# A change to a kernel

A Trainium2 kernel in raw Bass. Each change is traced through the code before it is run; then its result is given, and at the end why.

## The inputs

From the reference program:

~~~python
D_MODEL = 1024
BATCH = 1
SEQ = 512
DEPTH = 1
N_MEM = 256
D_MIX = D_MODEL
HEAD_DIM = 64
RET_WIDTH = D_MIX // 2
RWKV_WIDTH = D_MIX - RET_WIDTH
RET_HEADS = RET_WIDTH // HEAD_DIM
RWKV_HEADS = RWKV_WIDTH // HEAD_DIM
RET_CHUNK = 128
ROPE_BASE = 10000.0
DECAY_LORA = 64
AAA_LORA = 64
GATE_LORA = 160
RET_PROJ = 4 * RET_WIDTH
RWKV_PROJ = 3 * RWKV_WIDTH + DECAY_LORA + AAA_LORA + GATE_LORA
D_IN_PROJ = RET_PROJ + RWKV_PROJ
XATTN_HEADS = 4
XATTN_HEAD_DIM = D_MODEL // XATTN_HEADS
D_FF = 4 * D_MODEL
RMS_EPS = 1e-6
GN_EPS_RET = 1e-5
GN_EPS_RWKV = 64e-5
N_MIXERS = 4
N_HEADS_TOTAL = D_MODEL // HEAD_DIM
HPM = N_HEADS_TOTAL // N_MIXERS
GW = HPM * HEAD_DIM
MIX_WIDTH = GW * N_MIXERS
DIFF_QK_DIM = HEAD_DIM // 2
D_FF_2 = 2816
CONV_WIDTH = 3
NUM_BUCKETS = 32
MAX_EXACT = NUM_BUCKETS // 2
MAX_DISTANCE = 128
N_BIAS_HEADS = 2 * HPM
Q_BLOCK = 128
CMP_LEN = 32
CMP_STRIDE = 16
SEL_LEN = 64
N_SEL = 16
WINDOW = 512
FORCED_SCORE = 1.0e4
NEG = -1.0e30
EPS = 1e-6
def setup_inputs(seed=0):
    out = dict(first_inputs(seed))
    for name, value in second_inputs(seed + 1).items():
        if name != "x":
            out[name + "_2"] = value
    return out
def setup_inputs(seed=0):
    import zlib
    import numpy as np
    out = dict(_drawn_inputs(seed))
    spreads = {}
    factors = {'ret_gn_w': 2.909,
     'ret_gn_b': 6.914,
     'rwkv_w_up': 8.0,
     'rwkv_a0': 3.73,
     'rwkv_a_up': 3.728,
     'rwkv_k_k': 3.344,
     'rwkv_k_a': 2.977,
     'rwkv_gn_w': 3.242,
     'rwkv_gn_b': 8.0,
     'norm_xattn': 8.0,
     'norm_mem': 7.541,
     'norm_mix_g_2': 8.0,
     'norm_ffn_g_2': 8.0,
     'diff_qnorm_g_2': 8.0,
     'diff_knorm_g_2': 8.0,
     'diff_lambda_2': 24.256,
     'diff_subln_g_2': 41.865,
     'fox_qnorm_g_2': 8.0,
     'fox_knorm_g_2': 8.0,
     'fox_b_f_2': 36.571,
     'nsa_qnorm_g_2': 8.0,
     'nsa_knorm_g_2': 8.0,
     'ffn_conv_b_2': 23.691,
     'nsa_pe_2': 3.518}
    for name, (base, spread) in spreads.items():
        noise = np.random.default_rng([zlib.crc32(name.encode()), seed]).standard_normal(out[name].shape)
        drawn = base * np.exp(spread * noise) if base else spread * noise
        out[name] = __import__('jax').numpy.asarray(drawn.astype(out[name].dtype))
    for name, factor in factors.items():
        out[name] = (out[name] * factor).astype(out[name].dtype)
    return out
~~~

## The kernel

This version passes the check below. Parts that the changes do not touch are left out, as marked.

~~~python
from contextlib import ExitStack
import numpy as np
import concourse.bass as bass
from concourse import mybir
from concourse.alu_op_type import AluOpType as ALU
F32 = mybir.dt.float32
F32R = mybir.dt.float32r
I32 = mybir.dt.int32
ACT = mybir.ActivationFunctionType
AX = mybir.AxisListType
P = 128
S = 512
D = 1024
NT = S // P
KT = D // P
M = 256
HD = 64
C = 64
NC = S // C
# ... lines 20 to 101 left out
class Side:
# ... lines 103 to 105 left out
    def count(self, sem, n=1):
        self.seen[sem.name] = self.seen.get(sem.name, 0) + n
        return self.seen[sem.name]
    def skip(self, sem, n=1):
        self.count(sem, n)
# ... lines 111 to 113 left out
def build_program(nc, A, out):
    ctx = ExitStack()
    with ctx:
# ... lines 117 to 119 left out
        def sem(name):
            if name not in sems:
                sems[name] = ctx.enter_context(nc.semaphore(name))
            return sems[name]
# ... lines 124 to 128 left out
        X = sb("X", NT, D)
# ... lines 130 to 147 left out
        small = sb("small", 768)
        modc = sb("modulation_cols", 64)
        ps = ctx.enter_context(nc.psum_tensor("ps", [P, 8, 512], F32))
# ... lines 151 to 162 left out
        def col(name, i=0):
            o = ROWS[name][0] + i
            return pcols[:, o:o + 1]
# ... lines 166 to 168 left out
        ident, sum64, sum32, swap, ones = (cst(n) for n in ("ident", "sum64", "sum32", "swap", "ones"))
        EPS6, EPS_RET, EPS_RWKV, ONE, HALF_PI = (eps[:, i:i + 1] for i in range(5))
        MINUS_HALF = eps[:, 8:12]
        stage_sem = sem("stage_end")
        act_order, dve_order = sem("act_order"), sem("dve_order")
# ... lines 174 to 176 left out
        MOD_ACC = view(17408, 512)
# ... lines 178 to 213 left out
        def lay_stream(products, banks_of):
# ... lines 215 to 235 left out
            for n, ch in enumerate(flat):
# ... lines 237 to 252 left out
                elif ch["pieces"]:
# ... lines 254 to 261 left out
        def fill(steps, n):
            for _ in range(n):
                next(steps, None)
# ... lines 265 to 321 left out
        def evac_steps(side, me, chunks):
            for ch in chunks:
# ... lines 324 to 331 left out
                for b in ch["blocks"]:
# ... lines 333 to 337 left out
                    elif b["last"] and b["other"]:
                        b["other"](side, bank_free[b["owner"]], b["free"])
                    yield
        def add_modulation(v, ch):
            v.wait_ge(w_landed[ch["raw_slot"]], ch["landed"])
            w = cut(slot_of(ch), ch)
            for k in range(ch["nk"]):
                kt = ch["k0"] + k
                if k:
                    v.wait_ge(dve_order, v.count(dve_order))
                elif kt:
                    v.wait_ge(mod_used, ch["scaled"] - 1)
                done = mod_used if k == ch["nk"] - 1 else dve_order
                if kt == 0:
                    nc.vector.tensor_scalar(MOD_ACC, w[:, k], C_ACT[:, kt:kt + 1], None, ALU.mult).then_inc(done, 1)
                else:
                    nc.vector.scalar_tensor_tensor(out=MOD_ACC, in0=w[:, k], scalar=C_ACT[:, kt:kt + 1],
                                                   in1=MOD_ACC, op0=ALU.mult, op1=ALU.add).then_inc(done, 1)
        def stream_weights(sp):
            for ch in STREAM:
# ... lines 358 to 362 left out
                o, dst = 0, cut(slot_of(ch), ch)
                for src in ch["pieces"]:
                    sp.dma_start(dst[:, :, o:o + src.shape[2]], src).then_inc(w_landed[ch["raw_slot"]], 16)
                    o += src.shape[2]
        def act_copy_to(dst):
            return lambda side, src, free, value: nc.scalar.copy(dst, src).then_inc(free, 1)
        def dve_copy_to(dst):
            return lambda side, src, free, value: nc.vector.tensor_copy(dst, src).then_inc(free, 1)
        def copy_to(owner, dst):
            return act_copy_to(dst) if owner == "act" else dve_copy_to(dst)
        def add_to(dst):
            return lambda side, src, free, value: nc.vector.tensor_tensor(dst, dst, src, ALU.add).then_inc(free, 1)
# ... lines 375 to 380 left out
        def rows_of_params():
            pieces_ = []
            for name, (at, n) in ROWS.items():
# ... lines 384 to 388 left out
                elif name == "fox_b_f_2":
                    pieces = [(prow[r:r + 1, t, 0:4], src)]
                elif name in ("diff_qnorm_g_2", "diff_knorm_g_2"):
                    pieces = [(prow[r:r + 1, t, 32 * j:32 * j + 32], src) for j in range(4)]
                elif name in ("diff_subln_g_2", "fox_qnorm_g_2", "fox_knorm_g_2", "nsa_qnorm_g_2"):
                    pieces = [(prow[r:r + 1, t, 64 * j:64 * j + 64], src) for j in range(2)]
                elif name == "nsa_knorm_g_2":
                    pieces = [(prow[r:r + 3, t, 64 * j:64 * j + 64], src[0]) for j in range(2)]
                elif name == "rwkv_r_k":
                    pieces = [(prow[r:r + n, t, :], src[0].rearrange("(n a) d -> n (a d)", a=2))]
                elif name == "ffn_conv_w_2":
                    pieces = [(prow[r:r + n, t, :], src.rearrange("l c o (n p) -> (l c o n) p", p=P))]
                elif name == "norm_final":
# ... lines 402 to 407 left out
        def load_params_act(a):
            nc.scalar.preload_act_table_set(SILU_SET)
            a.eng.dma_start(SIN.bitcast(I32), A["positions"].to_broadcast([P, S])).then_inc(pos_loaded, 16)
# ... lines 411 to 414 left out
            for dst, src in param_pieces[0::2]:
                a.eng.dma_start(dst, src).then_inc(param_rows, 16)
# ... lines 417 to 419 left out
        def load_params_sp(sp):
            sp.dma_start(X[:, :, :], A["x"].rearrange("a (t p) d -> p (a t) d", p=P)).then_inc(x_loaded, 16)
            sp.dma_start(consts[:, :], A["consts1"]).then_inc(const_loaded, 16)
            sp.wait_ge(params_zero, 1)
            for dst, src in param_pieces[1::2]:
                sp.dma_start(dst, src).then_inc(param_rows, 16)
# ... lines 426 to 474 left out
        def norm_act(a, src, nt, gain, high, low, shift=None):
            w = nt * P
            for t in range(nt // 2):
                ins = nc.scalar.activation(HS[:, t, :], src[:, t, :], ACT.Square, accum_out=stat[:, t:t + 1])
            ins.then_inc(squares_by_act, 1)
            for k in range(KT):
# ... lines 481 to 483 left out
                else:
                    a.wait_ge(turned, a.count(turned))
                    ins = nc.scalar.activation(high[:, k, 0:w], ps[:, k, 0:w], ACT.Copy, scale=gain(k))
                ins.then_inc(norm_high, 1)
            if shift:
                a.skip(turned, KT)
        def norm_dve(v, src, nt, gain, high, low, shift=None):
# ... lines 491 to 500 left out
            def shifted(k):
                v.wait_ge(turned, v.count(turned))
                nc.vector.tensor_scalar(XS[:, k, 0:w], ps[:, k, 0:w], gain(k), shift(k), ALU.mult,
# ... lines 504 to 507 left out
            for k in range(KT):
# ... lines 509 to 515 left out
                else:
                    nc.vector.scalar_tensor_tensor(out=low[:, k, 0:w], in0=ps[:, k, 0:w], scalar=gain(k),
                                                   in1=high[:, k, 0:w].bitcast(F32), op0=ALU.mult,
                                                   op1=ALU.subtract).then_inc(norm_low, 1)
            if not shift:
                v.skip(turned, KT)
        def norm_pe(pe, src, nt, gain, high, low, shift=None):
# ... lines 523 to 542 left out
        VR = view(6144, 4, S)
        RW = view(8192, 15, S)
        COS, SIN = view(15872, S), view(16384, S)
        RAW = view(16896, 2, S)
        W_IN = A["w_in"][0]
# ... lines 548 to 550 left out
        def shift_tokens(tile, m):
            n = SHIFTED[tile] - 1
            raw = RAW[0:m, n % 2, :]
            def evac(a, src, free, value):
# ... lines 555 to 557 left out
                elif n == 0:
                    a.wait_ge(rotated, 8)
                nc.scalar.activation(raw, src, ACT.Copy, scale=col("rwkv_mu", tile)[0:m]).then_inc(free, 1)
# ... lines 561 to 577 left out
        def plain(dst):
            return dict(evac=act_copy_to(dst))
        w_in = [two_tiles(c0 + f * P, [plain(dst[:, f + i, :]) for i in range(2)])
                for c0, dst in ((0, QT), (512, KTt)) for f in (0, 2)]
        w_in += [chunk(W_IN, 1024 + c, 1280 + c, [
            by_token(0, 256, h_rows(t), "act", act_copy_to(VR[:, t, c:c + 256])) for t in range(NT)]) for c in (0, 256)]
        w_in += [two_tiles(1536 + f * P, [plain(GT[:, f + i, :]) for i in range(2)]) for f in (0, 2)]
        w_in += [two_tiles(2048 + f * P, [shift_tokens(f + i, P) for i in range(2)]) for f in SHIFT_ORDER[0:14:2]]
        w_in.append(two_tiles(3840, [shift_tokens(14, 32)], (32,)))
        def kept_by_act(side, chunks, n):
            side.wait_ge(bank_free["act"], chunks[n]["blocks"][-1]["free"])
# ... lines 589 to 623 left out
        def swap_pe(pe, q_or_k):
            kept_by_act(pe, w_in, 2 * q_or_k + 1)
# ... lines 626 to 636 left out
        def rotate_pool(g):
            for n in range(8):
                if n % 4 == 0:
                    kept_by_act(g, w_in, 2 * (n // 4) + 1)
                if n >= 2:
                    g.wait_ge(rotated, n - 1)
                nc.gpsimd.tensor_tensor(RAW[:, n % 2, :], rot_tile(n), COS, ALU.mult).then_inc(rot_cos, 1)
        silu_g = sem("silu_g")
        DECAY = yT[:, :, :]
        YR, GD, GSQ = QT, KTt, VR
        SCO = view(17920, 3, 1024).rearrange("p s (e q) -> p s e q", e=2)
# ... lines 648 to 655 stand in the diff
                if s == 0:
                    pe.wait_ge(rotated, 8)
                w = S - kt * P
                for e in range(2):
                    n, b = 2 * s + e, slice(64 * e, 64 * e + 64)
                    if n >= 4:
                        pe.wait_ge(ret_decayed, n - 3)
                    nc.tensor.matmul(ps[:, 2 + n % 4, 0:w], KTt[b, p_, kt * P:(kt + 1) * P],
                                     QT[b, p_, kt * P:S], start=True, stop=True).then_inc(ret_scores, 1)
# ... lines 665 to 672 stand in the diff
                for e in range(2):
                    h = 2 * p_ + e
                    last = nc.tensor.matmul(ps[64 * e:64 * e + 64, 6 + p_ % 2, kt * P:S],
# ... lines 676 to 681 stand in the diff
            if s == 0:
                v.wait_ge(front_loaded, 48)
            if s >= 3:
                v.wait_ge(ret_pv, s - 2)
            for e in range(2):
                n = 2 * s + e
                v.wait_ge(ret_scores, n + 1)
                nc.vector.tensor_tensor(SCO[:, s % 3, e, 0:w], ps[:, 2 + n % 4, 0:w],
                                        DECAY[:, 2 * p_ + e, 0:w], ALU.mult).then_inc(ret_decayed, 1)
# ... lines 691 to 722 stand in the diff
                nc.scalar.activation(GSQ[:, f, :], ps[:, 2 + f, :], ACT.Ln, bias=EPS_RET,
                                     scale=1.0 / HD).then_inc(act_order, 1)
            nc.scalar.preload_act_table_set(EXP_SET)
            for f in range(4):
# ... lines 727 to 743 stand in the diff
                a.wait_ge(gn_var, a.count(gn_var))
                nc.scalar.activation(SQ[:, f, :], ps[:, 4 + f, :], ACT.Ln, bias=eps_col,
                                     scale=1.0 / HD).then_inc(act_order, 1)
            for f in range(4):
                a.wait_ge(act_order, a.count(act_order))
# ... lines 749 to 761 stand in the diff
        SIG, CUM, KSC, AA = view(0, 4, S), view(2048, 4, S), view(4096, 4, S), view(6144, 4, S)
        AT, BT, KKS, BON = view(17920, 4, S), yT[:, 4:8, :], yT[:, 4:8, :], hT2[:, 0:4, :]
        RESET, BON_IN = view(19968, S), view(19968, 2, S)
        T1, W_, WI, T2 = SIG, KSC, CUM, AT
        RT, KTW, VT = RW[:, 0:4, :], RW[:, 4:8, :], RW[:, 8:12, :]
        WUP, GUP0, GUP1 = small[:, 0:512], hT2[:, 4, :], hT2[:, 5, :]
# ... lines 768 to 774 left out
        def lora_w_pe(pe):
            pe.wait_ge(front_loaded, 48)
            pe.wait_ge(lora_in, 1)
            pe.wait_ge(gn_rstd, 4)
# ... lines 779 to 786 left out
        def lora_act(a):
# ... lines 788 to 790 left out
            for f in range(4):
                a.wait_ge(lora_w, f + 1)
                nc.scalar.activation(SIG[:, f, :], ps[:, 2 + f, :], ACT.Sigmoid, bias=col("rwkv_w0", f)).then_inc(sig_w, 1)
        def rate_act(a):
            for f in range(4):
                a.wait_ge(lora_a, f + 1)
                nc.scalar.activation(AA[:, f, :], ps[:, (6, 7, 2, 3)[f], :], ACT.Sigmoid,
                                     bias=col("rwkv_a0", f)).then_inc(sig_a, 1)
            for f in range(4):
                a.wait_ge(sig_a, f + 1)
                nc.scalar.activation(KSC[:, f, :], AA[:, f, :], ACT.Identity, scale=col("rwkv_k_a", f),
                                     bias=ONE_MINUS_KA[:, f:f + 1]).then_inc(key_scale, 1)
        def keys_act(a, f):
            a.wait_ge(shift_added, SHIFTED[4 + f])
            nc.scalar.activation(KKS[:, f, :], KTW[:, f, :], ACT.Square, scale=col("rwkv_k_k", f)).then_inc(kk_squared, 1)
            nc.scalar.activation(T2[:, f, :], KTW[:, f, :], ACT.Copy, scale=col("rwkv_k_k", f)).then_inc(kk_scaled, 1)
        def kk_pe(pe):
            pe.wait_ge(sig_w, 4)
            pe.wait_ge(sig_a, 4)
            for f in range(4):
                pe.wait_ge(kk_squared, f + 1)
                nc.tensor.matmul(ps[:, 2 + f, :], sum64, KKS[:, f, :], start=True, stop=True).then_inc(kk_sum, 1)
# ... lines 813 to 837 left out
        def keys_dve(v, f):
            v.wait_ge(key_scale, f + 1)
            v.wait_ge(kk_scaled, f + 1)
            nc.vector.tensor_tensor(KTW[:, f, :], KTW[:, f, :], KSC[:, f, :], ALU.mult).then_inc(key_scaled, 1)
# ... lines 842 to 845 left out
        def removal_dve(v, f):
# ... lines 847 to 851 left out
            nc.vector.scalar_tensor_tensor(out=AT[:, f, :], in0=T2[:, f, :], scalar=-1.0, in1=T1[:, f, :],
# ... lines 853 to 856 left out
        def receptance_dve(v, f):
# ... lines 858 to 861 left out
            nc.vector.scalar_tensor_tensor(out=BON_IN[:, f % 2, :], in0=RT[:, f, :], scalar=col("rwkv_r_k", f),
                                           in1=KTW[:, f, :], op0=ALU.mult, op1=ALU.mult).then_inc(bonus_in, 1)
# ... lines 864 to 868 left out
            nc.vector.tensor_tensor(KTW[:, f, :], KTW[:, f, :], WI[:, f, :], ALU.mult)
        def bonus_pe(pe, f):
            pe.wait_ge(kk_floor, 4)
            pe.wait_ge(bonus_in, f + 1)
            nc.tensor.matmul(ps[:, 2 + f, :], sum64, BON_IN[:, f % 2, :], start=True, stop=True).then_inc(bonus_sum, 1)
        def bonus_dve(v, f):
            v.wait_ge(bonus_sum, f + 1)
            v.wait_ge(shift_added, SHIFTED[8 + f])
            v.wait_ge(acc_done, w_in[-1]["blocks"][-1]["acc"])
            nc.vector.tensor_tensor(BON[:, f, :], ps[:, 2 + f, :], VT[:, f, :], ALU.mult)
        def front1_pe(pe):
            dense = product_steps(pe, w_in, 2)
            fill(dense, 10)
            swap_pe(pe, 0)
            fill(dense, 8)
            swap_pe(pe, 1)
            fill(dense, 5)
            for s in range(18):
# ... lines 887 to 895 stand in the diff
            lora_a_pe(pe, 0)
            lora_a_pe(pe, 1)
            fill(dense, 1)
            lora_a_pe(pe, 2)
# ... lines 900 to 907 left out
            pe.skip(gn_squared, 4)
        def front1_act(a):
            dense = evac_steps(a, "act", w_in)
# ... lines 911 to 917 left out
            kept_by_act(a, w_in, 7)
# ... lines 919 to 938 left out
                fill(dense, 1)
                decays_act(a, f)
            fill(dense, 62)
            nc.scalar.preload_act_table_set(SIGMOID_SET)
# ... lines 943 to 949 stand in the diff
            fill(dense, 10)
            for n in range(4):
                rotate_dve(v, n)
                fill(dense, 2)
# ... lines 954 to 966 stand in the diff
            fill(dense, 5)
            keys_dve(v, 0)
            keys_dve(v, 1)
            fill(dense, 2)
# ... lines 971 to 975 left out
                fill(dense, 1)
                removal_dve(v, f)
                fill(dense, 1)
                receptance_dve(v, f)
# ... lines 980 to 987 stand in the diff
        MT, XM, ML, YM, XT = (pairs_view(o) for o in (0, 2048, 4096, 6144, 15872))
        inv_gram, inv_kept, inv_masked, inv_y, inv_y_kept, inv_xt, inv_x = (sem("inv_" + n) for n in (
            "gram", "kept", "masked", "y", "y_kept", "xt_sum", "x_sum"))
        def bank_pair(n):
            return ps[:, n, :].rearrange("p (c t) -> p c t", c=NC)
        def over_chunks(mask):
            return cst(mask).rearrange("p (o t) -> p o t", o=1).to_broadcast([P, NC, 64])
        def chunk_products(bank, lhsT, rhs, u):
            for c in range(NC):
# ... lines 997 to 1001 left out
        def of_cols(t):
            return lambda b, u, c: t[b, u, c * C:(c + 1) * C]
        def of_pairs(t):
            return lambda b, u, c: t[b, u, c, :]
        def invert_pe(pe):
            for u in range(NPAIR):
                chunk_products(u, of_cols(BT), of_cols(AT), u).then_inc(inv_gram, 1)
                chunk_products(4 + u, of_cols(AT), of_cols(BT), u).then_inc(inv_gram, 1)
# ... lines 1010 to 1018 left out
        def invert_act(a):
            a.eng.dma_start(GUP0, A["rwkv_g_up"][0, 0:P]).then_inc(gate_up_loaded, 16)
            a.eng.dma_start(GUP1[0:32], A["rwkv_g_up"][0, P:P + 32]).then_inc(gate_up_loaded, 16)
            for u in range(NPAIR):
                a.wait_ge(inv_gram, a.count(inv_gram))
                nc.scalar.copy(MT[:, u], bank_pair(u)).then_inc(inv_kept, 1)
                a.skip(inv_gram)
            for lv in range(1, 6):
                for u in range(NPAIR):
                    a.wait_ge(inv_y, a.count(inv_y))
                    nc.scalar.copy(YM[:, u], bank_pair(u)).then_inc(inv_y_kept, 1)
        def invert_dve(v):
            for u in range(NPAIR):
                v.wait_ge(inv_gram, v.count(inv_gram))
                v.wait_ge(inv_kept, v.count(inv_kept))
                nc.vector.tensor_tensor(XT[:, u], bank_pair(u), over_chunks("lev0_st"), ALU.mult).then_inc(dve_order, 1)
# ... lines 1035 to 1038 left out
                nc.vector.tensor_tensor(XM[:, u], bank_pair(4 + u), over_chunks("lev0_ts"), ALU.mult).then_inc(dve_order, 1)
# ... lines 1040 to 1043 left out
            for lv in range(1, 6):
                for u in range(NPAIR):
# ... lines 1046 to 1048 left out
                    nc.vector.tensor_tensor(XT[:, u], XT[:, u], bank_pair(u), ALU.add)
                    if lv < 5:
                        nc.vector.tensor_tensor(XM[:, u], XM[:, u], bank_pair(4 + u), ALU.add).then_inc(dve_order, 1)
                        v.wait_ge(dve_order, v.count(dve_order))
                        nc.vector.tensor_tensor(ML[:, u], MT[:, u], over_chunks(f"lev{lv + 1}_st"),
                                                ALU.mult).then_inc(inv_masked, 1)
        NTm, RBT, RKT, VTOK = (pairs_view(o) for o in (0, 2048, 4096, 6144))
        BTOK, KTOK = (hT[:, 4 * i:4 * i + 4, :].rearrange("p u (c t) -> p u c t", c=NC) for i in range(2))
        gram_done, gram_by_act, gram_by_dve = sem("gram_done"), sem("gram_kept_act"), sem("gram_kept_dve")
# ... lines 1058 to 1074 stand in the diff
                if mask is None:
                    a.wait_ge(gram_done, a.count(gram_done, 0))
                    nc.scalar.copy(dst[:, u], bank_pair(n % 8)).then_inc(gram_by_act, 1)
# ... lines 1078 to 1084 stand in the diff
        STATE = view(19968, 2, 256).rearrange("p b (u d) -> p b u d", u=4)
        STMP = view(20480, 256).rearrange("p (u d) -> p u d", u=4)
        RHS = small[:, 0:256].rearrange("p (u d) -> p u d", u=4)
        UU = small[:, 256:768].rearrange("p (b u d) -> p b u d", b=2, u=4)
        YW = KTW
# ... lines 1090 to 1094 left out
        def scan_pe(pe):
# ... lines 1096 to 1101 left out
            def outputs(c, us):
                for u in us:
                    last = mm(lambda b: ps[b, 3 + c % 2, 64 * u:64 * u + 64], lambda b: [
                        *([(STATE[b, c % 2, u, :], RT[b, u, c * C:(c + 1) * C])] if c else []),
                        (UU[b, c % 2, u, :], RBT[b, u, c, :]), (VTOK[b, u, c, :], RKT[b, u, c, :])])
                if 3 in us:
                    last.then_inc(sc_y, 1)
            for c in range(NC):
                if c:
                    pe.wait_ge(sc_s_ready, pe.count(sc_s_ready))
                for u in range(NPAIR):
                    last = mm(lambda b: ps[b, 0, 64 * u:64 * u + 64], lambda b: [
                        *([(AT[b, u, c * C:(c + 1) * C], STATE[b, c % 2, u, :])] if c else []),
                        (NTm[b, u, c, :], VTOK[b, u, c, :])])
# ... lines 1116 to 1127 left out
                if c < NC - 1:
                    for u in range(NPAIR):
                        last = mm(lambda b: ps[b, 2, 64 * u:64 * u + 64], lambda b: [
                            (BTOK[b, u, c, :], UU[b, c % 2, u, :]), (KTOK[b, u, c, :], VTOK[b, u, c, :])])
                    last.then_inc(sc_s, 1)
            pe.wait_ge(sc_y_kept, pe.count(sc_y_kept))
            outputs(NC - 1, (0, 1, 2, 3))
            pe.skip(sc_y_kept, 2)
        def scan_act(a):
            def keep_y(c):
                a.wait_ge(sc_y, a.count(sc_y))
                nc.scalar.copy(YW[:, :, c * C:(c + 1) * C],
                               ps[:, 3 + c % 2, 0:256].rearrange("p (u d) -> p u d", u=4)).then_inc(sc_y_kept, 1)
            for c in range(NC):
# ... lines 1142 to 1148 left out
            keep_y(NC - 1)
        def scan_dve(v):
            for c in range(NC - 1):
                wend = WEND[:, :, c:c + 1].to_broadcast([P, 4, 64])
# ... lines 1153 to 1161 left out
            v.skip(sc_s_ready)
        GW, WD, WSQ = view(0, 4, S), view(2048, 4, S), view(4096, 4, S)
# ... lines 1164 to 1172 left out
        def gate_act(a):
            a.wait_ge(gate_sum, a.count(gate_sum))
            nc.scalar.copy(GW, ps[:, 4:8, :]).then_inc(gate_kept, 1)
        def rwkv_out_pe(pe):
            head_norm_pe(pe, YW, WSQ, beside=gate_pe)
        MEMR = view(8192, 2, D)
        mem_loaded = sem("mem_loaded")
# ... lines 1180 to 1186 stand in the diff
            def finish(f):
                if f == 0:
                    v.wait_ge(gate_kept, v.count(gate_kept))
                nc.vector.scalar_tensor_tensor(out=WD[:, f, :], in0=WD[:, f, :], scalar=col("rwkv_gn_b", f),
                                               in1=BON[:, f, :], op0=ALU.add, op1=ALU.add).then_inc(dve_order, 1)
                v.wait_ge(dve_order, v.count(dve_order))
                nc.vector.tensor_tensor(yT[:, 4 + f, :], WD[:, f, :], GW[:, f, :], ALU.mult)
            head_norm_dve(v, YW, WD, WSQ, lambda f: col("rwkv_gn_w", f), finish)
        def into_residual(W):
            return [ch for c0 in (0, 512) for ch in rows_chunks(
                W, c0, 512, NT, h_rows, lambda t: "dve", lambda t, c0=c0: add_to(X[:, t, c0:c0 + 512]))]
# ... lines 1198 to 1218 left out
        def attention_pe(pe, plan, PT):
# ... lines 1220 to 1241 left out
            def times_v(grp):
                pe.wait_ge(sa_kept, base_kept + grp["last_item"] + 1)
                buf = grp["g"] % 2
                for i, (b, v_of, dst) in enumerate(grp["outs"]):
# ... lines 1246 to 1261 left out
            pe.skip(sa_shifted, len(plan["maps"]))
            pe.skip(sa_kept, len(items))
            pe.skip(sa_out_kept, plan["n_out"])
        def attention_dve(v, plan, SR):
# ... lines 1266 to 1305 left out
            v.skip(sa_turned, len(items))
        def attention_act(a, plan, SR, PT):
# ... lines 1308 to 1327 left out
            def keep_out(grp):
                if grp["ends"]:
                    a.wait_ge(sa_pv, base_pv + grp["g"] + 1)
                    for i, (b, v_of, dst) in enumerate(grp["outs"]):
                        nc.scalar.copy(dst, ps[b, 6 + (grp["out0"] + i) % 2, :]).then_inc(sa_out_kept, 1)
# ... lines 1333 to 1339 left out
            a.skip(sa_pv, len(plan["groups"]))
# ... lines 1341 to 1349 left out
        def scaled_copy(dst, s):
            return lambda side, src, free, value: nc.scalar.activation(
                dst, src, ACT.Copy, scale=s).then_inc(free, 1)
# ... lines 1353 to 1387 left out
        def mod_chunks(g):
# ... lines 1389 to 1392 left out
            sums = dict(pairs=None, columns=[(MOD_ACC[:, i * P:(i + 1) * P], ones[:, 0:1]) for i in range(4)],
                        m=P, n=4, first=True, last=True, owner="dve", evac=mod_evac(g), other=None)
            return halves + [dict(pieces=[], blocks=[sums], kind="modulation_sum", scaled=2 * g + 2)]
# ... lines 1396 to 1409 left out
        def relu_squared(part, i):
            x = XM2[:, i % 2, :]
            def evac(a, src, free, value):
# ... lines 1413 to 1416 left out
                nc.scalar.activation(x, x, ACT.Square).then_inc(act_order, 1)
# ... lines 1418 to 1430 left out
        def mlp_down_part(part):
            return down_part(A["mlp_w_down"][0], part, KT, lambda t, c0: add_to(X[:, t, c0:c0 + 512]))
# ... lines 1433 to 1437 left out
        for g in range(12):
            first, second, sums = mod_chunks(g)
            mlp += [mlp_only.pop(0), first] + ([mlp_only.pop(0)] if g % 3 < 2 else []) + \
                [second, mlp_only.pop(0), sums]
# ... lines 1442 to 1445 left out
        BIAS_D, BIAS_N = view(13376, 4, S), view(15424, 4, TOEP)
        bias_loaded = sem("bias_tables_loaded")
        def last_norm_act(a):
            a.eng.dma_start(GAIN, A["norm_final"].rearrange("(o n) -> o n", o=1).to_broadcast([P, D]))\
             .then_inc(gain_loaded, 16)
            for t in range(NT // 2):
                ins = nc.scalar.activation(XSQ[:, t, :], X[:, t, :], ACT.Square, accum_out=stat[:, t:t + 1])
            ins.then_inc(squares_by_act, 1)
            for h in range(8):
                w = S if h < 4 else TOEP
                src = bass.AP(tensor=bias_dram.tensor, offset=h * VEC, ap=[[1, P], [1, w]])
                dst = BIAS_D[:, h, :] if h < 4 else BIAS_N[:, h - 4, :]
                a.eng.dma_start(dst, src).then_inc(bias_loaded, 16)
        def last_norm_dve(v):
            for t in range(NT // 2, NT):
                ins = nc.vector.tensor_tensor_reduce(out=XSQ[:, t, :], in0=X[:, t, :], in1=X[:, t, :], scale=1.0,
# ... lines 1462 to 1466 left out
            for t in range(NT):
                nc.vector.scalar_tensor_tensor(out=X[:, t, :], in0=X[:, t, :], scalar=stat[:, 8 + t:9 + t],
# ... lines 1469 to 1486 left out
        def tables_act(a):
            last_norm_act(a)
            a.eng.dma_start(LV, A["diff_lambda_2"].rearrange("l a d -> l (a d)").to_broadcast([P, 128]))\
# ... lines 1490 to 1495 left out
        def tables_pe(pe):
# ... lines 1497 to 1502 left out
            pe.skip(bias_flip_kept, 6)
        def tables_dve(v):
# ... lines 1505 to 1518 left out
            for i, (name, s) in enumerate((("diff_qnorm_g_2", 32 ** -0.5), ("fox_qnorm_g_2", 64 ** -0.5),
                                           ("nsa_qnorm_g_2", 64 ** -0.5))):
                nc.vector.tensor_scalar(Q_GAINS[:, i:i + 1], col(name), s, None, ALU.mult)
# ... lines 1522 to 1553 left out
        PHI = yT[:, 0:4, :].rearrange("p a (b c) -> p (a b) c", c=HD)
        KVP = yT[:, 6, :], yT[:, 7, :]
        SQ_NSA, SQ_DIFF, SQ_FOX = QK[:, 12:16, :], yT[:, 0:4, :], QK[:, 12:16, :]
        PER, PET, KC, KCS, KCD, VCT, FORGET_Q = (small[:, o:o + n] for o, n in (
            (0, P), (128, 32), (161, NCMP), (192, NCMP), (223, NCMP), (256, HD), (320, 16)))
        FZ, F1, F2 = FL[0:4, 0, :], FL[0:4, 1, :], view(20288, S)[0:4]
        FORGET_IN = VB[:, :, 908:912]
        (per_loaded, prep_loaded, pe_turned, forget_turned, forget_in, fg_ln, forget_cum, gates_exp,
         kv_shifted, qk_squared, qk_sums, qk_ln, qk_rstd, cmp_sum, cmp_ready, cmp_sq, cmp_ss, cmp_rstd, cmp_normed,
         cmp_dup) = (sem("prep_" + n) for n in (
             "position_terms_loaded", "tables_loaded", "pe_turned", "forget_turned", "forget_in", "forget_ln",
             "forget_sums", "gates_exp", "kv_shifted", "squares", "sums", "ln", "rstd", "cmp_sum", "cmp_ready",
             "cmp_squares", "cmp_sums", "cmp_rstd", "cmp_normed", "cmp_spread"))
        GAIN_NSA = [lambda f: Q_GAINS[:, 2:3] if f < 2 else col("nsa_knorm_g_2", f - 1)][0]
        GAIN_DIFF = [lambda f: Q_GAINS[:, 0:1] if f < 2 else col("diff_knorm_g_2")][0]
        GAIN_FOX = [lambda f: Q_GAINS[:, 1:2] if f < 2 else col("fox_knorm_g_2")][0]
        def columns_kept(side, n):
            side.wait_ge(bank_free["act"], w_in_2[n]["blocks"][-1]["free"])
        def sparse_pe(pe, dense):
# ... lines 1573 to 1581 left out
            for f in range(4):
                last = nc.tensor.matmul(ps[:, (2, 3, 4, 7)[f], :], sum64, SQ_NSA[:, f, :], start=True, stop=True)
# ... lines 1584 to 1596 left out
            nc.tensor.matmul(ps[0:64, 5, 0:NCMP], sum64[0:64, 0:64], KCS[0:64], start=True, stop=True)\
# ... lines 1598 to 1604 left out
            nc.tensor.matmul(ps[0:NCMP, 6, 192:192 + HD], KC[64:128], ident[64:128, 64:128], start=True, stop=True)
# ... lines 1606 to 1609 left out
        def sparse_act(a, dense):
# ... lines 1611 to 1617 left out
            nc.scalar.activation(SQ_NSA, QK[:, 8:12, :], ACT.Square).then_inc(qk_squared, 1)
# ... lines 1619 to 1626 left out
            nc.scalar.activation(KCS[0:64], KC[0:64], ACT.Square).then_inc(cmp_sq, 1)
            fill(dense, 1)
            a.wait_ge(cmp_ss, 1)
            nc.scalar.activation(KCS[0:64], ps[0:64, 5, 0:NCMP], ACT.Ln, bias=EPS6[0:64],
                                 scale=1.0 / HD).then_inc(act_order, 1)
# ... lines 1632 to 1636 left out
        def sparse_dve(v, dense):
# ... lines 1638 to 1641 left out
            nc.vector.tensor_scalar(FZ, ps[0:4, 5, :], col("fox_b_f_2")[0:4], None, ALU.add).then_inc(forget_in, 1)
# ... lines 1643 to 1647 left out
            for i in range(2):
                pe16 = PET[:, 16 * i:16 * i + 16].rearrange("p (o l) -> p o l", o=1).to_broadcast([P, 32, 16])
# ... lines 1650 to 1662 left out
            nc.vector.tensor_tensor_scan(FZ, ones[0:4, 0:1].to_broadcast([4, S]), F2, 0.0, ALU.mult,
# ... lines 1664 to 1669 left out
            nc.vector.scalar_tensor_tensor(out=KC[0:64], in0=KC[0:64], scalar=col("nsa_knorm_g_2", 0)[0:64],
# ... lines 1671 to 1679 left out
            nc.vector.tensor_copy(VCT[0:NCMP], ps[0:NCMP, 6, 192:192 + HD])
        def norms_pe(pe, dense):
            for i, (mat, SQ) in enumerate(((sum32, SQ_DIFF), (sum64, SQ_FOX))):
# ... lines 1683 to 1685 left out
                for f in range(4):
                    last = nc.tensor.matmul(ps[:, 2 + f, :], mat, SQ[:, f, :], start=True, stop=True)
                last.then_inc(qk_sums, 1)
                fill(dense, 8 if i == 0 else 2)
        def norms_act(a, dense):
            columns_kept(a, 8)
            nc.scalar.activation(SQ_DIFF, QK[:, 0:4, :], ACT.Square).then_inc(qk_squared, 1)
# ... lines 1693 to 1697 left out
            nc.scalar.activation(SQ_FOX, QK[:, 4:8, :], ACT.Square).then_inc(qk_squared, 1)
# ... lines 1699 to 1739 left out
        FOX_BIAS = hT2[:, 0:4, :].rearrange("p (b e) k -> p b e k", b=2)
# ... lines 1741 to 1921 left out
        def fox_bias_pool(g):
            g.wait_ge(fox_kept, 4)
            for it in FOX_ITEMS:
# ... lines 1925 to 1927 left out
                for e in range(2):
                    h = 2 * (it["pair"] - 2) + e
                    q = FORGET_Q[:, 4 * it["t"] + h:4 * it["t"] + h + 1]
                    dst = FOX_BIAS[:, i % 2, e, 0:w]
                    nc.gpsimd.tensor_scalar(dst, NEG_FORGET_K[:, h, 0:w], q, None, ALU.add).then_inc(pool_order, 1)
# ... lines 1933 to 1990 left out
        def stick_act(a, dense):
            def magnitudes(pair, e):
# ... lines 1993 to 1995 left out
                nc.scalar.activation(EX[e], st_sums(e), ACT.Abs, scale=HD ** -0.5).then_inc(st_abs, 1)
# ... lines 1997 to 2036 left out
        def stick_dve(v, dense):
            def scaled(pair, e):
# ... lines 2039 to 2041 left out
                nc.vector.tensor_scalar(ZS[e], st_sums(e), HD ** -0.5, None, ALU.mult).then_inc(st_scaled, 1)
# ... lines 2043 to 2099 left out
        def subnorm_act(a):
            nc.scalar.activation(DSQ, yT[:, 0:2, :], ACT.Square).then_inc(qk_squared, 1)
            a.wait_ge(qk_sums, 4)
            nc.scalar.activation(DSQ, ps[:, 0:2, :], ACT.Ln, bias=EPS6, scale=1.0 / HD).then_inc(act_order, 1)
# ... lines 2104 to 2119 left out
        def gated_add(rows, tmp):
            def of(t, c0):
                def evac(v, src, free, value):
                    nc.vector.tensor_tensor(tmp, src, rows[:, c0:c0 + 512], ALU.mult).then_inc(free, 1)
                    v.wait_ge(free, value)
                    nc.vector.tensor_tensor(X[:, t, c0:c0 + 512], X[:, t, c0:c0 + 512], tmp, ALU.add).then_inc(dve_order, 1)
# ... lines 2126 to 2136 left out
        def conv_evac(f):
            def tap(i):
                return col("ffn_conv_w_2", i * NF + f)
            def evac(v, src, free, value):
# ... lines 2141 to 2143 left out
                nc.vector.tensor_scalar(g, GRAW, tap(2), col("ffn_conv_b_2", f), ALU.mult, ALU.add).then_inc(dve_order, 1)
# ... lines 2145 to 2192 left out
        def _(sp):
# ... lines 2194 to 2196 left out
            sp.dma_start(out.rearrange("a (t p) d -> p (a t) d", p=P), X[:, :, :]).then_inc(out_stored, 16)
# ... lines 2198 to 2389 left out
~~~

## The check

Each version is built for the chip and then run in the instruction-level simulator with its race detector on. The run must end, and the outputs must be finite and agree with the reference within bounds. A version can fail by a data race, a semaphore race, a deadlock, NaN or inf, wrong values, a read of memory that it has not written, or a refusal by the build. The simulator fills memory that was never written with NaN and refuses most reads of bytes that still belong to an earlier tile. The race detector takes semaphore waits and drains, with what follows from them, as order. Queue order serves between TensorE's matmuls and transposes, except in the row-tile case below; on another engine it does not order a compute instruction's write after an earlier compute instruction's read, whatever the distance. It also counts as data races, when nothing orders them, two engines on one PSUM bank and 32-partition quadrant, reads included; two matmuls from different row tiles of one tiling mode into one bank and quadrant; and two Pool instructions in which different Q7 cores both read or both write the same 16 partitions, the cores being counted from each operand's start partition. A wait on an engine's compute instruction covers its earlier compute instructions. Most reads of SBUF or PSUM bytes last written under another tensor's name are refused, padding included.

## Change 1, to the kernel above

~~~diff
--- before.py
+++ after.py
@@ -648,8 +648,9 @@
         front_loaded, ret_scores, ret_decayed, ret_pv, ret_kept = (sem(n) for n in (
             "front_tables_loaded", "ret_scores", "ret_decayed", "ret_pv", "ret_out_kept"))
         ret_done = sem("ret_normed")
-        gn_mu, gn_centred, gn_squared, gn_var, gn_rstd = (sem(n) for n in (
-            "gn_mu", "gn_centred", "gn_squared", "gn_var", "gn_rstd"))
+        gn_squared, gn_var, gn_rstd, values_centred = (sem(n) for n in (
+            "gn_squared", "gn_var", "gn_rstd", "ret_values_centred"))
+        V_SUMS = small[:, 512:544].rearrange("p (t h) -> p t h", t=NT)
         def retention_pe(pe, s):
             if s < 16:
                 p_, kt = divmod(s, NT)
@@ -665,8 +666,8 @@
             if s >= 2:
                 p_, kt = divmod(s - 2, NT)
                 w = S - kt * P
-                if s == 2:
-                    kept_by_act(pe, w_in, 5)
+                if s < 6:
+                    pe.wait_ge(values_centred, kt + 1)
                 if kt == 0 and p_ >= 2:
                     pe.wait_ge(ret_kept, p_ - 1)
                 pe.wait_ge(ret_decayed, 2 * (s - 2) + 2)
@@ -676,6 +677,15 @@
                                             VR[:, kt, h * 64:(h + 1) * 64], SCO[:, (s - 2) % 3, e, 0:w],
                                             start=kt == 0, stop=kt == NT - 1)
                 last.then_inc(ret_pv, 1)
+        def centre_values_dve(v, t):
+            heads = VR[:, t, :].rearrange("p (h d) -> p h d", d=HD)
+            sums = V_SUMS[:, t, :].rearrange("p (h o) -> p h o", o=1)
+            if t == 0:
+                kept_by_act(v, w_in, 5)
+            nc.vector.tensor_reduce(out=V_SUMS[:, t, :], in_=heads, op=ALU.add, axis=AX.X).then_inc(dve_order, 1)
+            v.wait_ge(dve_order, v.count(dve_order))
+            nc.vector.scalar_tensor_tensor(out=heads, in0=sums.to_broadcast([P, 8, HD]), scalar=-1.0 / HD, in1=heads,
+                                           op0=ALU.mult, op1=ALU.add).then_inc(values_centred, 1)
         def retention_dve(v, s):
             p_, kt = divmod(s, NT)
             w = S - kt * P
@@ -691,32 +701,23 @@
         def retention_keep(a, p_):
             a.wait_ge(ret_pv, 4 * p_ + 4)
             nc.scalar.copy(YR[:, p_, :], ps[:, 6 + p_ % 2, :]).then_inc(ret_kept, 1)
-        def ret_means_pe(pe):
-            pe.wait_ge(ret_kept, 4)
-            for f in range(4):
-                nc.tensor.matmul(ps[:, 2 + f, :], sum64, YR[:, f, :], start=True, stop=True).then_inc(gn_mu, 1)
         def ret_vars_pe(pe):
             for f in range(4):
                 pe.wait_ge(gn_squared, f + 1)
                 nc.tensor.matmul(ps[:, 2 + f, :], sum64, GSQ[:, f, :], start=True, stop=True).then_inc(gn_var, 1)
-        def ret_centre_dve(v):
-            for f in range(4):
-                v.wait_ge(gn_mu, f + 1)
-                nc.vector.scalar_tensor_tensor(out=GD[:, f, :], in0=ps[:, 2 + f, :], scalar=-1.0 / HD, in1=YR[:, f, :],
-                                               op0=ALU.mult, op1=ALU.add).then_inc(gn_centred, 1)
         def ret_scale_dve(v):
             v.wait_ge(silu_g, 1)
             for f in range(4):
                 v.wait_ge(gn_rstd, f + 1)
-                nc.vector.scalar_tensor_tensor(out=GD[:, f, :], in0=GD[:, f, :], scalar=col("ret_gn_w", f),
+                nc.vector.scalar_tensor_tensor(out=GD[:, f, :], in0=YR[:, f, :], scalar=col("ret_gn_w", f),
                                                in1=GSQ[:, f, :], op0=ALU.mult, op1=ALU.mult).then_inc(dve_order, 1)
                 v.wait_ge(dve_order, v.count(dve_order))
                 nc.vector.scalar_tensor_tensor(out=yT[:, f, :], in0=GD[:, f, :], scalar=col("ret_gn_b", f),
                                                in1=GT[:, f, :], op0=ALU.add, op1=ALU.mult).then_inc(ret_done, 1)
         def ret_squares_act(a):
             for f in range(4):
-                a.wait_ge(gn_centred, f + 1)
-                nc.scalar.activation(GSQ[:, f, :], GD[:, f, :], ACT.Square).then_inc(gn_squared, 1)
+                a.wait_ge(ret_kept, f + 1)
+                nc.scalar.activation(GSQ[:, f, :], YR[:, f, :], ACT.Square).then_inc(gn_squared, 1)
         def ret_rstd_act(a):
             for f in range(4):
                 a.wait_ge(gn_var, f + 1)
@@ -727,17 +728,14 @@
                 a.wait_ge(act_order, a.count(act_order))
                 nc.scalar.activation(GSQ[:, f, :], GSQ[:, f, :], ACT.Exp, scale=-0.5).then_inc(gn_rstd, 1)
         def head_norm_pe(pe, Y, SQ, beside=None):
-            for f in range(4):
-                nc.tensor.matmul(ps[:, f, :], sum64, Y[:, f, :], start=True, stop=True).then_inc(gn_mu, 1)
             if beside:
                 beside(pe)
             for f in range(4):
                 pe.wait_ge(gn_squared, pe.count(gn_squared))
                 nc.tensor.matmul(ps[:, 4 + f, :], sum64, SQ[:, f, :], start=True, stop=True).then_inc(gn_var, 1)
-        def head_norm_act(a, DV, SQ, eps_col, beside=None):
-            for f in range(4):
-                a.wait_ge(gn_centred, a.count(gn_centred))
-                nc.scalar.activation(SQ[:, f, :], DV[:, f, :], ACT.Square).then_inc(gn_squared, 1)
+        def head_norm_act(a, Y, SQ, eps_col, beside=None):
+            for f in range(4):
+                nc.scalar.activation(SQ[:, f, :], Y[:, f, :], ACT.Square).then_inc(gn_squared, 1)
             if beside:
                 beside(a)
             for f in range(4):
@@ -749,13 +747,8 @@
                 nc.scalar.activation(SQ[:, f, :], SQ[:, f, :], ACT.Exp, scale=-0.5).then_inc(gn_rstd, 1)
         def head_norm_dve(v, Y, DV, SQ, gain, finish):
             for f in range(4):
-                v.wait_ge(gn_mu, v.count(gn_mu))
-                nc.vector.scalar_tensor_tensor(out=DV[:, f, :], in0=ps[:, f, :], scalar=-1.0 / HD, in1=Y[:, f, :],
-                                               op0=ALU.mult, op1=ALU.add).then_inc(gn_centred, 1)
-            v.skip(gn_centred, 4)
-            for f in range(4):
                 v.wait_ge(gn_rstd, v.count(gn_rstd))
-                nc.vector.scalar_tensor_tensor(out=DV[:, f, :], in0=DV[:, f, :], scalar=gain(f), in1=SQ[:, f, :],
+                nc.vector.scalar_tensor_tensor(out=DV[:, f, :], in0=Y[:, f, :], scalar=gain(f), in1=SQ[:, f, :],
                                                op0=ALU.mult, op1=ALU.mult).then_inc(dve_order, 1)
                 v.wait_ge(dve_order, v.count(dve_order))
                 finish(f)
@@ -887,9 +880,7 @@
                 retention_pe(pe, s)
                 if s % 2:
                     fill(dense, 1)
-            fill(dense, 1)
-            ret_means_pe(pe)
-            fill(dense, 3)
+            fill(dense, 4)
             ret_vars_pe(pe)
             fill(dense, 3)
             lora_w_pe(pe)
@@ -943,7 +934,6 @@
             a.wait_ge(shift_added, SHIFTED[14])
             nc.scalar.activation(RW[:, 13, :], RW[:, 13, :], ACT.Sigmoid)
             nc.scalar.activation(RW[0:32, 14, :], RW[0:32, 14, :], ACT.Sigmoid)
-            a.skip(gn_centred, 4)
             a.skip(gn_var, 4)
         def front1_dve(v):
             dense = evac_steps(v, "dve", w_in)
@@ -954,13 +944,13 @@
             for n in range(4, 8):
                 rotate_dve(v, n)
                 fill(dense, 1)
+            for t in range(NT):
+                centre_values_dve(v, t)
             for s in range(16):
                 retention_dve(v, s)
                 if s % 2:
                     fill(dense, 1)
-            fill(dense, 3)
-            ret_centre_dve(v)
-            fill(dense, 3)
+            fill(dense, 6)
             ret_scale_dve(v)
             fill(dense, 3)
             cum_dve(v)
@@ -980,8 +970,6 @@
             fill(dense, 62)
             for f in range(4):
                 bonus_dve(v, f)
-            v.skip(gn_mu, 4)
-            v.skip(gn_centred, 4)
             v.skip(gn_rstd, 4)
         def pairs_view(o):
             return arena[:, o:o + 2048].rearrange("p (u c t) -> p u c t", u=4, c=NC)
@@ -1058,17 +1046,18 @@
         def id64(b, u, c):
             return ident[b, b]
         GRAMS = [
-            (of_cols(KTW), of_cols(AT), NTm, "strict_st"), (of_cols(VT), id64, VTOK, None),
+            (of_cols(KTW), of_cols(AT), NTm, "strict_st"), (of_cols(VT), id64, VTOK, "centred"),
             (of_cols(BT), of_cols(RT), RBT, "incl_st"), (of_cols(BT), id64, BTOK, None),
             (of_cols(KTW), of_cols(RT), RKT, "incl_st"), (of_cols(KTW), id64, KTOK, None)]
         ALL_GRAMS = [(u, *g) for u in range(NPAIR) for g in GRAMS]
         def grams_pe(pe):
             for n, (u, lhsT, rhs, dst, mask) in enumerate(ALL_GRAMS):
                 if n >= 8:
-                    pe.wait_ge(gram_by_dve if mask else gram_by_act, pe.count(gram_by_dve if mask else gram_by_act))
+                    kept = gram_by_dve if ALL_GRAMS[n - 8][4] else gram_by_act
+                    pe.wait_ge(kept, pe.count(kept))
                 chunk_products(n % 8, lhsT, rhs, u).then_inc(gram_done, 1)
-            pe.skip(gram_by_dve, 4)
-            pe.skip(gram_by_act, 4)
+            for g in ALL_GRAMS[-8:]:
+                pe.skip(gram_by_dve if g[4] else gram_by_act)
         def grams_act(a):
             for n, (u, lhsT, rhs, dst, mask) in enumerate(ALL_GRAMS):
                 a.skip(gram_done)
@@ -1078,7 +1067,16 @@
         def grams_dve(v):
             for n, (u, lhsT, rhs, dst, mask) in enumerate(ALL_GRAMS):
                 v.skip(gram_done)
-                if mask:
+                if mask == "centred":
+                    sums = V_SUMS[:, u, :].rearrange("p (c o) -> p c o", o=1)
+                    v.wait_ge(gram_done, v.count(gram_done, 0))
+                    nc.vector.tensor_reduce(out=V_SUMS[:, u, :], in_=bank_pair(n % 8), op=ALU.add,
+                                            axis=AX.X).then_inc(dve_order, 1)
+                    v.wait_ge(dve_order, v.count(dve_order))
+                    nc.vector.scalar_tensor_tensor(out=dst[:, u], in0=sums.to_broadcast([P, NC, HD]), scalar=-1.0 / HD,
+                                                   in1=bank_pair(n % 8), op0=ALU.mult,
+                                                   op1=ALU.add).then_inc(gram_by_dve, 1)
+                elif mask:
                     v.wait_ge(gram_done, v.count(gram_done, 0))
                     nc.vector.tensor_tensor(dst[:, u], bank_pair(n % 8), over_chunks(mask),
                                             ALU.mult).then_inc(gram_by_dve, 1)
@@ -1180,7 +1178,7 @@
         def rwkv_out_act(a):
             a.eng.dma_start(MEMR, A["mem"].rearrange("a (t p) d -> p (a t) d", p=P)).then_inc(mem_loaded, 16)
             nc.scalar.preload_act_table_set(LN_SET)
-            head_norm_act(a, WD, WSQ, EPS_RWKV, beside=gate_act)
+            head_norm_act(a, YW, WSQ, EPS_RWKV, beside=gate_act)
             nc.scalar.preload_act_table_set(EXP_SET)
             a.wait_ge(mem_loaded, a.count(mem_loaded, 16))
         def rwkv_out_dve(v):
~~~

### Trace

1. The hunks, in the diff's order.
 - Names: `gn_mu` and `gn_centred` go. `values_centred` and `V_SUMS = small[:, 512:544]` come.
 - `retention_pe`: for s 2 to 5 it waits on `values_centred` instead of `kept_by_act`.
 - `centre_values_dve`: new, two DVE instructions per t on VR and V_SUMS.
 - `ret_means_pe` and `ret_centre_dve` go. `ret_scale_dve` and `ret_squares_act` read YR directly.
 - `head_norm_pe/act/dve`: no mean pass, banks 0 to 3 unused, squares taken from Y.
 - `front1_*`: fills merged, skips removed, centring placed before retention.
 - GRAMS: VTOK moves from ACT to DVE with mask "centred". `grams_pe` counts and `grams_dve` change.
 - `rwkv_out_act` passes YW.

2. Is the algebra right? Retention output is linear in V over the head's 64 columns, so subtracting each token's head mean from V gives an output with zero head mean. The RWKV scan is also linear in VTOK along d, and its state is skipped at c = 0 (`if c`), so nothing uncentred enters. The bonus uses VT, not VTOK (`ps[:, 2 + f, :], VT[:, f, :]`), and is added in `finish` after scaling. Values agree.

3. Shapes. `VR[:, t, :]` is 512 wide, so heads is [128, 8, 64]. V_SUMS is 32 columns, 4 by 8. In grams, lhsT is VT's [64 d, 64 tokens] with an identity, so the bank holds tokens on partitions and (c, d) along the row. The X reduction gives [128, 8], and NC = 8. The second DVE instruction takes sums from SBUF and one tensor from PSUM, within the one-PSUM-input limit that the Trainium skill's PSUM page gives. The dtype of `small` is in lines left out, so a low-precision check on the sum cannot be settled here.

4. Who writes VR before centring? Chunks 4 and 5 of w_in fill VR's columns 0 to 255 and 256 to 511. `kept_by_act(v, w_in, 5)` covers both, since ACT's `free` count rises in order. Each reduce increments `dve_order` and is waited for before the subtraction reads V_SUMS. At s = 2..5, kt = 0..3 and the PE waits for 1, 2, 3, 4. Later pairs reuse values already waited for.

5. Could the new DVE wait hang? Chunks 0 to 3 have two blocks each and chunks 4 and 5 have four, so chunk 5 ends at block 16. DVE has taken 10 + 8 + 4 = 22 fills before centring, and the PE 23 before s = 0. At s = 2 the PE waits for `ret_decayed` 1, which now follows centring. That needs chunk 5 kept, and the old PE required the same at s = 2 with no fill in between. No cycle appears.

6. GSQ is VR. Does `a.wait_ge(ret_kept, f + 1)` let ACT overwrite VR[:, 0] while pairs 1 to 3 still read it? The old squares needed `gn_centred`, hence `ret_kept` 4, so all four `retention_keep` calls precede them in ACT's program. The last waits for `ret_pv` 16. All reads of VR are finished by then. The wait also orders the square after ACT's own YR copy.

7. `ret_vars_pe` writes banks 2 to 5, last read by `retention_dve`. `gn_squared` follows `ret_pv` 16, which follows `ret_decayed` 32. PE's fills are 4 where there were 1 + 3, and DVE's 6 where there were 3 + 3, so the dense schedule keeps its totals.

8. YR is now read later, in `ret_scale_dve`. YR is QT. QT's offset is left out, but VR at 6144 and `SIG ... view(0, 4, S)` make a shared region likely. `lora_act` writes SIG after `lora_w`, and `lora_w_pe` waits for `gn_rstd` 4, which only shows that ACT is done. Could SIG overwrite YR under DVE's read? `ret_done` counts exactly these DVE steps. Its waiter is not printed, yet one must exist: AA = view(6144) is GSQ, which the same DVE instruction reads, and the printed `rate_act` waits only for `lora_a` before writing AA. If that wait stands ahead of SIG's loop (lines 788 to 790 are left out), the access is ordered. If it stands only ahead of `rate_act`, this is a race. The deciding lines are absent, so this stays open.

9. GD is KTt: its score reads end before `ret_pv` 16, and `gn_rstd` follows that. GD is then read and written by DVE with `dve_order` waits.

10. Grams counts. The masks per u are DVE, DVE, DVE, ACT, DVE, ACT: 16 and 8 in all. For n = 8 the PE waits on the owner of 0 (DVE, 1), for n = 9 on 1 (DVE, 2), for n = 11 on 3 (ACT, 1), and for n = 23 on 15, which is position 3 (ACT). The last eight are skipped by owner, ending at 16 and 8. `grams_act` ignores VTOK because its mask is not None, and of ACT and DVE only DVE reads that product. The skips keep the totals.

11. V_SUMS reuse. The write in grams follows centring's read through `values_centred`, the PE and `gn_rstd`. UU = small[:, 256:768] overwrites it in the scan. WUP ends at 512. Other early users of 512 to 544 are not printed.

12. Does `head_norm_act` read YW with no wait after ACT's own `keep_y`? The old PE read YW at the start of `head_norm_pe` with no wait either. That needed an order from ACT's last copy to the new stage, and `stage_sem` exists for this. Such a stage end has to cover ACT's copies. Its lines are left out, but the old mean matmul could not have been ordered otherwise.

13. Banks 4 to 7: `gate_pe` fills them and the variance matmuls overwrite them. In ACT's program the squares precede `gate_act`, before and after the change alike, so `gn_squared` never protected the gate banks. A `gate_kept` wait inside `gate_pe` is implied by that. ACT's squares need nothing from the PE, so no cycle forms.

14. Skips: `pe.skip(gn_squared, 4)`, `a.skip(gn_var, 4)` and `v.skip(gn_rstd, 4)` remain, so the second norm waits for 5 to 8. The removed skips belong to removed semaphores only.

15. Weighing. Algebra, shapes, counts and the VR/GSQ alias hold. The riskiest access is DVE's later read of YR against ACT's write of SIG, which a `ret_done` wait ahead of `lora_act`'s loop would close. Such a wait must exist for GSQ, but its place is unseen. The forecast is a narrow pass, with a data race as the main alternative.

Verdict before the run: it passes the check (chance of passing: 55 in 100).

### Result

The version passed the check.

## Why change 1 passed

A near version failed with a data race:

~~~text
RaceCondition: Single-core race (core 0)
WRITE(sb_small) without proper synchronization with prior op READ(sb_small) which is DVE instruction #259, but this WRITE is only synchronized with DVE instructions through #258.
Prior Instruction I-2826 : DVE TensorScalarPtr wait:S[dve_order]>=66 out=[dt.float32@sb_arena_set+6144:[[21050, 128], [1, 512]]] in=[dt.float32@sb_small_set+512:[[768, 128], [1, 8], [0, 64]], -0.015625, dt.float32@ps_set+512:[[4096, 128], [1, 512]]] op0=AluOpType.mult reverse0=False op1=AluOpType.add reverse1=False apply_transpose=False is_tensor_scalar_addr=False is_scalar_tensor_tensor=True is_tensor_tensor_scan=False negate_second_output=False  update:S[gram_kept_dve]++1
[cut]
~~~

From that version to this one:

~~~diff
--- before.py
+++ after.py
@@ -1069,7 +1069,7 @@
                 v.skip(gram_done)
                 if mask == "centred":
-                    sums = V_SUMS[:, 0, :].rearrange("p (c o) -> p c o", o=1)
+                    sums = V_SUMS[:, u, :].rearrange("p (c o) -> p c o", o=1)
                     v.wait_ge(gram_done, v.count(gram_done, 0))
-                    nc.vector.tensor_reduce(out=V_SUMS[:, 0, :], in_=bank_pair(n % 8), op=ALU.add,
+                    nc.vector.tensor_reduce(out=V_SUMS[:, u, :], in_=bank_pair(n % 8), op=ALU.add,
                                             axis=AX.X).then_inc(dve_order, 1)
                     v.wait_ge(dve_order, v.count(dve_order))
~~~

The easiest place to break is `V_SUMS` in `grams_dve`. Each head group is summed into it, then the subtraction reads it. `v.wait_ge(dve_order, ...)` orders that read after its own sum. Nothing directly orders the next group's sum after that read, because the subtraction increments only `gram_by_dve`, for which `grams_dve` does not wait.

The near version wrote `V_SUMS[:, 0, :]` for every `u`. Its message shows the u = 0 subtraction as DVE #259: `sb_small_set+512`, PSUM at +512 (bank 1, n = 1) and output at arena +6144 (`VTOK`). The unnamed WRITE is likely the u = 1 reduction. It is synchronized only through #258, likely the u = 0 reduction.

The u = 1 reduction waits for the `gram_done` of n = 7. The PE takes n = 7 before its first bank-reuse wait (`if n >= 8`), so no path leads back through `gram_by_dve`.

This version writes `V_SUMS[:, u, :]`: columns 512, 520, 528 and 536 onward, eight each. No group overwrites another's sums, and `centre_values_dve` separates its four `t` the same way.

The deciding rule is in the stated check, and the message applies it: outside TensorE, queue order does not order a compute instruction's write after an earlier compute instruction's read. How the shared-slice version behaves on a chip was not run.

The trace in hindsight. The forecast was right, but no step examined one group's reduction against the previous group's subtraction. Step 11 treated centring against grams and the scan's UU, but not one group against the next, and step 15 ranked YR against SIG highest.

Step 5's "with no fill in between" holds only between the PE's waits inside s = 2: `if s % 2` makes the PE fill once after s = 1, and the step leaves out that DVE's fill there now falls behind centring.

Steps 6, 8, 11, 12 and 13 lean on left-out lines: where `ret_squares_act` is called, who waits for `ret_done`, the scan's waits, `stage_sem` and `gate_pe`. The pass settles for the simulator the YR read left open in step 8, and step 3's low-precision doubt. The counts in steps 7 and 10 recount correctly. Step 14's last sentence is too wide: the diff also removes `pe.skip(gram_by_dve, 4)` and `pe.skip(gram_by_act, 4)`, whose semaphores remain, and the new loop in `grams_pe` replaces them.

To carry over. When a change adds a scratch buffer that one DVE instruction writes and the next reads inside a loop, check the next iteration's write against the previous read: it needs its own slice, or a wait or an explicit drain that covers that read.
